# A change to a kernel

A Trainium2 kernel in raw Bass. Each change is traced through the code before it is run; then its result is given, and at the end why.

## The inputs

From the reference program:

~~~python
D_MODEL = 2048
BATCH = 1
SEQ = 256
DEPTH = 1
DEC_BATCH = 8
DEC_SEQ = 1
PAST_LEN = 2048
PAGE_SIZE = 128
CONV_WIDTH = D_MODEL // 2
RET_WIDTH = D_MODEL - CONV_WIDTH
RET_HEADS = 8
RET_HEAD_DIM = RET_WIDTH // RET_HEADS
CONV_K = 3
RET_CHUNK = 128
ROPE_BASE = 10000.0
IN_WIDTH = 3 * CONV_WIDTH + 4 * RET_WIDTH
PEER_HEADS = 8
PEER_NKEYS = 128
PEER_N = PEER_NKEYS * PEER_NKEYS
PEER_QDIM = 256
PEER_HALF = PEER_QDIM // 2
PEER_TOPK = 16
PEER_TOKEN_BLOCK = 128
EPS = 1e-6
GN_EPS = 1e-5
kernel_name = "hymba_conv_retention_peer_step"
_drawn_inputs = setup_inputs
def setup_inputs(seed: int = 0) -> dict:
    key = jax.random.key(seed)
    ks = jax.random.split(key, 16)
    f32 = jnp.float32
    nrm = lambda k, s, sc: jax.random.normal(k, s, f32) * sc
    return {
        'x_prompt': nrm(ks[0], (BATCH, SEQ, D_MODEL), 1.0),
        'x_sample': nrm(ks[1], (DEC_BATCH, DEC_SEQ, D_MODEL), 1.0),
        'state_conv': nrm(ks[2], (DEPTH, DEC_BATCH, CONV_K - 1, CONV_WIDTH), 1.0),
        'state_ret': nrm(ks[3], (DEPTH, DEC_BATCH, RET_HEADS, RET_HEAD_DIM, RET_HEAD_DIM), 1.0),
        'norm_mix_g': 1.0 + nrm(ks[4], (DEPTH, D_MODEL), 0.02),
        'w_in': nrm(ks[5], (DEPTH, D_MODEL, IN_WIDTH), D_MODEL ** -0.5),
        'conv_w': nrm(ks[6], (DEPTH, CONV_K, CONV_WIDTH), CONV_K ** -0.5),
        'ret_gn_g': 1.0 + nrm(ks[7], (DEPTH, RET_WIDTH), 0.02),
        'ret_gn_b': nrm(ks[8], (DEPTH, RET_WIDTH), 0.02),
        'w_out': nrm(ks[9], (DEPTH, D_MODEL, D_MODEL), D_MODEL ** -0.5),
        'norm_ffn_g': 1.0 + nrm(ks[10], (DEPTH, D_MODEL), 0.02),
        'peer_w_q': nrm(ks[11], (DEPTH, D_MODEL, PEER_HEADS * PEER_QDIM), D_MODEL ** -0.5),
        'peer_sub_keys': nrm(ks[12], (DEPTH, PEER_HEADS, 2, PEER_NKEYS, PEER_HALF), PEER_HALF ** -0.5),
        'peer_u': nrm(ks[13], (DEPTH, PEER_N, D_MODEL), D_MODEL ** -0.5),
        'peer_v': nrm(ks[14], (DEPTH, PEER_N, D_MODEL), PEER_HEADS ** -0.5),
        'norm_final_g': 1.0 + nrm(ks[15], (D_MODEL,), 0.02),
    }
def setup_inputs(seed=0):
    import zlib
    import numpy as np
    out = dict(_drawn_inputs(seed))
    spreads = {}
    factors = {'ret_gn_g': 11.877, 'ret_gn_b': 12.096, 'norm_final_g': 20.664, 'norm_ffn_g': 12.939}
    for name, (base, spread) in spreads.items():
        noise = np.random.default_rng([zlib.crc32(name.encode()), seed]).standard_normal(out[name].shape)
        drawn = base * np.exp(spread * noise) if base else spread * noise
        out[name] = __import__('jax').numpy.asarray(drawn.astype(out[name].dtype))
    for name, factor in factors.items():
        out[name] = (out[name] * factor).astype(out[name].dtype)
    return out
~~~

## The kernel

This version passes the check below. Parts that the changes do not touch are left out, as marked.

~~~python
from contextlib import ExitStack, contextmanager
import numpy as np
import concourse.bass as bass
from concourse import mybir
F32 = mybir.dt.float32
F32R = mybir.dt.float32r
U32 = mybir.dt.uint32
BF16 = mybir.dt.bfloat16
ALU = mybir.AluOpType
ACT = mybir.ActivationFunctionType
AX = mybir.AxisListType
P = 128
D = 2048
NPROMPT, NSAMPLE = 256, 8
T = NPROMPT + NSAMPLE
CH = D // P
HEADS = 8
HD = 128
PAST = 2048
NK, TOPK = 128, 16
SETS = 2 * HEADS
PICKS = HEADS * TOPK
EPS, GN_EPS = 1e-6, 1e-5
HALF = 8
HCOLS = HALF * P
# ... lines 26 to 31 stand in the diff
SPAN = 64
GB = 8
BATCHES = T // GB
STAGED = 3
BLOCKS = BATCHES // STAGED
QUAD = 4
QUADS = SPAN // QUAD
PARTS = 3
# ... lines 40 to 47 left out
W_MAIN = W_U0 + GROUP
TILES_ROUND = 2 * GROUP
# ... lines 50 to 87 left out
CHUNK_ORDER = [HEADS * part + h for h in range(HEADS) for part in (5, 4, 3, 6)] + \
              [HEADS * part + j for j in range(HEADS) for part in (2, 1, 0)]
CONSTS = {}
def layout_consts():
    at = 0
    for name, n in (("ones", P), ("ident", P), ("iota", P), ("cosq", T), ("sinq", T), ("cosk", T), ("sink", T),
                    ("decay", HEADS * P), ("xi", HEADS * P), ("zeta", HEADS), ("gchunk", HEADS),
                    ("gone", HEADS), ("diag", NSAMPLE), ("rows", 2 * TOPK)):
        CONSTS[name] = (at, n)
        at += n
    return at
NCONST = layout_consts()
KEEP = CONSTS["cosq"][0]
def shape_constants():
    f = np.float32
    c = np.zeros((P, NCONST), f)
    def put(name, v):
        at, n = CONSTS[name]
        c[:, at:at + n] = np.broadcast_to(np.asarray(v, f), (P, n))
    put("ones", 1.0)
# ... lines 108 to 129 left out
    at, n = CONSTS["diag"]
    c[0:STACK, at:at + n] = np.tile(np.eye(NSAMPLE), (STACK // NSAMPLE, 1))
    put("rows", ROW_STARTS + [0] + ROW_LENGTHS[:-1])
    return c
class Chain:
    def __init__(self, eng, sem):
        self.eng, self.sem, self.base, self.k = eng, sem, 0, 0
    def did(self, ins):
        ins.then_inc(self.sem, 1)
        self.k += 1
    def wait(self):
        self.eng.wait_ge(self.sem, self.base + self.k)
    @contextmanager
    def fori(self, lo, hi, per):
        base, k = self.base, self.k
        with self.eng.Fori(lo, hi) as i:
            self.base, self.k = base + k + (i - lo) * per, 0
            yield i
            assert self.k == per, f"{self.k} chained instructions in the loop's body, not {per}"
        self.base, self.k = base, k + (hi - lo) * per
def build(nc, halves, xT, conv_state, ret_state, norm_mix, conv_w, gn_g, gn_b, norm_ffn, keysT, norm_fin,
          consts, out_yT, out_conv, out_pret, out_sret):
    with ExitStack() as ctx:
        def sb(name, shape, dt=F32, scope=ctx):
            return scope.enter_context(nc.sbuf_tensor(name, shape, dt))
        def sem(name):
            return ctx.enter_context(nc.semaphore(name))
        raw = sb("raw", [P, RING, HALF, P])
        whi = sb("whi", [P, RING, HALF, P], F32R)
        wlo = sb("wlo", [P, RING, HALF, P], F32R)
        xhi = sb("xhi", [P, CH, T], F32R)
        xlo = sb("xlo", [P, CH, T], F32R)
        acc = sb("acc", [P, CH, T])
        keep = sb("keep", [P, KEEP])
        gains = sb("gains", [P, 3, CH])
        stats = sb("stats", [P, 3, T])
        meansq, rstd, newton = stats[:, 0], stats[:, 1], stats[:, 2]
        total = newton
        i1T = sb("i1T", [P, T, 2], BF16)
        i2T = sb("i2T", [P, T, 2], BF16)
        gate_parts = stats[:].rearrange("p a t -> p (a t)").bitcast(BF16)\
            .rearrange("p (n t d) -> p n t d", n=PARTS, d=2)
        iota16 = sb("iota16", [P, NK], BF16)
        pair = sb("pair", [P, 2, T])
        warm = sb("warm", [P, 4])
        r_tok = sb("r_tok", [P, 3])
        mix = ExitStack()
        xghi = sb("xghi", [P, CH, T], F32R, mix)
        xglo = sb("xglo", [P, CH, T], F32R, mix)
        tables = sb("tables", [P, NCONST - KEEP], F32, mix)
        vT = sb("vT", [P, T], F32, mix)
        kT = sb("kT", [P, T], F32, mix)
        qT = sb("qT", [P, T], F32, mix)
        swapped = sb("swapped", [P, T], F32, mix)
        rot = sb("rot", [P, T], F32, mix)
        v_tok = sb("v_tok", [P, 2, P], F32, mix)
# ... lines 186 to 209 left out
        rx = sb("rx", [P, T], F32, mix)
        rx2 = sb("rx2", [P, T], F32, mix)
        squares = sb("squares", [P, SQ_RING, T], F32, mix)
# ... lines 213 to 227 left out
        def carver(region):
            at = [0]
            def carve(*shape):
                n = int(np.prod(shape))
                at[0] += n
                assert at[0] <= ROUTE
                names = " ".join("abcd"[:len(shape)])
                return region[:, at[0] - n:at[0]].rearrange(f"p ({names}) -> p {names}",
# ... lines 236 to 282 left out
        bank = [ctx.enter_context(nc.psum_tensor(f"bank{b}", [P, 512], F32)) for b in range(8)]
        ones, ident, iota = (keep[:, CONSTS[n][0]:sum(CONSTS[n])] for n in ("ones", "ident", "iota"))
# ... lines 285 to 295 left out
        warm_set = sem("warm_set")
# ... lines 297 to 304 left out
        sq_ready = sem("sq_ready")
        sq_used = sem("sq_used")
        sq_summed = sem("sq_summed")
        sum_done = sem("sum_done")
        ms_ready = sem("ms_ready")
        root_ready = sem("root_ready")
# ... lines 311 to 352 left out
        y_out = sem("y_out")
        stored = sem("stored")
# ... lines 355 to 386 left out
        def _(sp):
            def x_block(c):
                sp.dma_start(acc[:, 4 * c:4 * c + 4, :], xT[:, 4 * c:4 * c + 4, :]).then_inc(x_in[c], 16)
            def first_half(s):
                sp.dma_start(raw[:, s], halves[s]).then_inc(raw_full[s], 16)
            sp.dma_start(gains[:, 0, :], norm_mix).then_inc(gain_in, 16)
# ... lines 393 to 399 left out
            sp.dma_start(keep[:], consts[:, 0:KEEP]).then_inc(keep_in, 16)
            first_half(3)
            def fetch(n, at):
                for s in range(RING):
                    sp.wait_ge(lo_done, n + s - (RING - 1))
                    sp.dma_start(raw[:, s], halves[at + s]).then_inc(raw_full[s], 16)
            turns = 2 * GROUP // RING
            with sp.Fori(1, 2 * (C_LEAD + GROUP) // RING) as r:
                fetch(r * RING, r * RING)
            with sp.Fori(1, LEAD) as g:
                for i in range(turns):
                    fetch(2 * (C_LEAD + g * GROUP) + i * RING, 2 * u_tile(g) + i * RING)
            with sp.Fori(0, MIXED) as g:
                n = 2 * (C_MAIN + g * TILES_ROUND)
                for i in range(turns):
                    fetch(n + i * RING, 2 * u_tile(g + LEAD) + i * RING)
                for i in range(turns):
                    fetch(n + 2 * GROUP + i * RING, 2 * v_tile(g) + i * RING)
            with sp.Fori(MIXED, GROUPS - 1) as g:
                for i in range(turns):
                    fetch(2 * (C_TAIL + (g - MIXED) * GROUP) + i * RING, 2 * v_tile(g) + i * RING)
# ... lines 421 to 430 stand in the diff
        def _(pool):
            pool.wait_ge(x_in[3], 16)
            pool.dma_start(tables[:], consts[:, KEEP:NCONST]).then_inc(consts_in, 16)
            for i, g in ((1, norm_ffn), (2, norm_fin)):
                pool.dma_start(gains[:, i, :], g).then_inc(consts_in, 16)
            pool.dma_start(gn[:, 0, :], gn_g).then_inc(consts_in, 16)
            pool.dma_start(gn[:, 1, :], gn_b).then_inc(consts_in, 16)
            pool.dma_start(cw[:], conv_w).then_inc(consts_in, 16)
# ... lines 439 to 456 left out
            at, n = CONSTS["rows"]
            pool.dma_start(rows_sb.rearrange("p n a -> p (n a)"), consts[:, at:at + n]).then_inc(keys_in, 16)
# ... lines 459 to 479 left out
        def _(act):
            def hi_half(r, off):
                s = off % RING
                act.wait_ge(raw_full[s], 16 * (r + off // RING + 1))
                if not (isinstance(r, int) and RING * r + off < RING):
                    act.wait_ge(half_used, RING * r + off - (RING - 1))
                nc.scalar.copy(whi[:, s], raw[:, s]).then_inc(hi_done, 1)
            def ahead(r, k):
                hi_half(r, 2 * k + 2)
                hi_half(r, 2 * k + 3)
            def tile_done(r, k):
                act.wait_ge(half_used, RING * r + 2 * k + 2)
            def squares_of(c, n, src):
                if not (isinstance(n, int) and n < CH + 2):
# ... lines 494 to 501 stand in the diff
                nc.scalar.copy(swapped[0:64], bank[k][64:128, 0:T])
                nc.scalar.copy(swapped[64:128], bank[k][0:64, 0:T]).then_inc(swap_ready, 1)
            def times_gains(i, c):
                nc.scalar.activation(xghi[:, c, :], acc[:, c, :], ACT.Identity, scale=gains[:, i, c:c + 1])\
                    .then_inc(xh_ready, 1)
            act.wait_ge(warm_set, 1)
            load_root(0)
            act.wait_ge(gain_in, 16)
            for c in range(CH):
                if c % 4 == 0:
                    act.wait_ge(x_in[c // 4], 16)
                times_gains(0, c)
                if c == 3:
                    hi_half(0, 0)
                if c == 11:
                    hi_half(0, 1)
            def first_squares():
# ... lines 519 to 532 stand in the diff
                tiles, att, norm = steps_of(h)
                if first:
                    first_squares()
                elif loads_tiles(h):
                    ahead(r, 0)
                if att:
                    act.wait_ge(turned, h)
                    nc.scalar.copy(v_tok[:], bank[4][:, 0:2 * P].rearrange("p (c e) -> p c e", c=2))
                    nc.scalar.copy(vs_tok[:], bank[4][0:STACK, 2 * P:3 * P]).then_inc(tok_ready, 1)
                if norm:
                    root(h)
# ... lines 544 to 566 left out
                if att:
                    act.wait_ge(dev_ready, h)
                    nc.scalar.activation(gnorm[:], dev[:], ACT.Square).then_inc(dsq_ready, 1)
# ... lines 570 to 580 left out
            for c in range(CH):
                ahead(r0, c)
                act.wait_ge(x1_ready, c + 1)
                squares_of(c, CH + c, acc[:, c, :])
                times_gains(1, c)
            samp_sets = samp.rearrange("p h c k -> p (h c) k")
            def scores_out(j, b):
# ... lines 588 to 592 left out
                for t in range(2):
                    nc.scalar.activation(sc[:, b, t], bank[4 + b][:, t * NK:(t + 1) * NK], ACT.Identity,
                                         scale=r_tok[:, t:t + 1])
                nc.scalar.activation(samp_sets[0:NSAMPLE, bass.ds(j, 1)],
                                     bank[4 + b][0:NSAMPLE, 2 * NK:3 * NK].unsqueeze(1), ACT.Identity,
                                     scale=r_tok[0:NSAMPLE, 2:3]).then_inc(sc_ready, 1)
            r0 = W_Q // 2
            act.wait_ge(keys_in, 32)
            def query_tiles(i):
                for k in range(4):
# ... lines 603 to 609 stand in the diff
                    nc.scalar.copy(qs[:, k % 2], bank[k][:, 0:T]).then_inc(q_ready, 1)
                    if not (first and k == 0):
                        scores_out(i * 4 + k - 1, (k - 1) % 2)
                    act.wait_ge(x2_ready, i * 4 + k + 1)
                    nc.scalar.copy(xhi[:, bass.ds(i * 4 + k, 1), :], pair[:, k % 2].unsqueeze(1)).then_inc(x2h_ready, 1)
            query_tiles(0)
            with act.Fori(1, SETS // 4) as i:
                query_tiles(i)
            scores_out(SETS - 1, (SETS - 1) % 2)
            def gelu_out(r, k, g):
                tile_done(r, k)
                b = k % BANKS
                nc.scalar.activation(hid[:, slot_of(g, k)], bank[b][:, 0:T].unsqueeze(1), ACT.Gelu)\
# ... lines 623 to 678 left out
                v_round(g, (g - MIXED) % 2)
            load_root(2)
            r = C_TAIL // 2 + (GROUPS - 1 - MIXED) * (GROUP // 2)
            for c in range(CH):
                if c % 2 == 0 and c // 2 < GROUP - 1:
                    ahead(r, c // 2)
                act.wait_ge(bank_free[c % BANKS],
                            FREED_TAIL + (GROUPS - 1 - MIXED) * (CH // BANKS) + c // BANKS + 1)
# ... lines 687 to 693 stand in the diff
                s = off % RING
                pe.wait_ge(lo_done, RING * r + off + 1)
                for c in range(HALF):
                    for sem_, need in (waits[c] if c in waits else ()):
                        pe.wait_ge(sem_, need)
                    nc.tensor.matmul(out, whi[:, s, c], mh[c], start=start and c == 0, stop=False)
                    nc.tensor.matmul(out, whi[:, s, c], ml[c], start=False, stop=False)
                    mm = nc.tensor.matmul(out, wlo[:, s, c], mh[c], start=False, stop=stop and c == HALF - 1)
                mm.then_inc(half_used, 1)
            def out_free(o4, off):
                if o4 is None or isinstance(o4, int) and BANKS * o4 + off < BANKS:
                    return
                pe.wait_ge(bank_free[off % BANKS], o4 + off // BANKS)
            def tile(r, k, o4, off, hi_, lo_, waits=({}, {}), between=None):
                out_free(o4, off)
                b = bank[off % BANKS][:, 0:T]
                half(r, 2 * k, b, [hi_[:, c, :] for c in range(HALF)], [lo_[:, c, :] for c in range(HALF)],
                     True, False, waits[0])
                if between:
                    between()
                half(r, 2 * k + 1, b, [hi_[:, HALF + c, :] for c in range(HALF)],
                     [lo_[:, HALF + c, :] for c in range(HALF)], False, True, waits[1])
# ... lines 716 to 725 stand in the diff
            def stacked(parts):
                return parts[:].rearrange("p a b s -> p (a b s)").bitcast(F32)
            def turn(p):
                pe.wait_ge(bank_free[0], p + 1)
                pe.wait_ge(rot_ready, 2 * p + 2)
                for t in range(2):
                    nc.tensor.transpose(bank[4][:, t * P:(t + 1) * P], vT[:, t * P:(t + 1) * P], ident)
                pe.wait_ge(v_parts_ready, p + 1)
                nc.tensor.transpose(bank[4][0:STACK, 2 * P:3 * P], stacked(v_parts), ident)
                for t in range(2):
                    nc.tensor.transpose(bank[5][:, t * P:(t + 1) * P], kT[:, t * P:(t + 1) * P], ident)
                pe.wait_ge(k_parts_ready, p + 1)
                nc.tensor.transpose(bank[5][0:STACK, 2 * P:3 * P], stacked(k_parts), ident)
                for t in range(2):
                    mm = nc.tensor.matmul(bank[6][:, t * P:(t + 1) * P], kT[:, t * P:(t + 1) * P],
                                          qT[:, t * P:(t + 1) * P], start=True, stop=True)
# ... lines 742 to 748 stand in the diff
                    nc.tensor.matmul(bank[7][:, t * P:(t + 1) * P], k_tok[:, t], v_tok[:, t], start=True, stop=True)
                for t in range(2):
                    mm = nc.tensor.matmul(bank[4 + t][:], ks_tok[:], v_diag[:, 4 * t:4 * t + 4, :],
                                          start=True, stop=True)
                mm.then_inc(st_done, 1)
            def outputs(p):
                pe.wait_ge(s1_ready, p + 1)
                nc.tensor.matmul(bank[6][:, 0:P], v_tok[:, 0], scored[:, 0], start=True, stop=True)
# ... lines 757 to 759 left out
                for b in range(NSAMPLE):
                    mm = nc.tensor.matmul(bank[6][:, NPROMPT + b:NPROMPT + b + 1], s_new[:, b],
                                          qT[:, NPROMPT + b:NPROMPT + b + 1], start=True, stop=True)
                mm.then_inc(o_done, 1)
            def mean(p):
                pe.wait_ge(o_ready, p + 1)
                nc.tensor.matmul(bank[7][:, 0:T], ones, oT[:], start=True, stop=True).then_inc(mean_done, 1)
            def variance(p):
                pe.wait_ge(dsq_ready, p + 1)
                nc.tensor.matmul(bank[7][:, 0:T], ones, gnorm[:], start=True, stop=True).then_inc(var_done, 1)
            def head(h):
                r, first = h * 2, isinstance(h, int) and h == 0
                tiles, att, _ = steps_of(h)
                for k, part in enumerate((turn, states, outputs, mean)):
                    if att:
                        part(h - 1)
# ... lines 776 to 789 left out
            def out_tiles(i):
                first = isinstance(i, int) and i == 0
                for k in range(4):
                    w = ({}, {})
                    if first and k == 0:
                        w = tuple({c: [(y_ready, y_turn(s * HALF + c) + 1)] for c in range(HALF)} for s in range(2))
# ... lines 796 to 801 left out
            def score(j, b):
# ... lines 803 to 805 left out
                for t, (t0, n) in enumerate(TOK):
                    mm = nc.tensor.matmul(bank[4 + b][0:n, t * NK:(t + 1) * NK], qs[:, b, t0:t0 + n],
                                          keys_sb[:, j, :], start=True, stop=True)
                mm.then_inc(sc_done, 1)
            def query_tiles(i):
                first = isinstance(i, int) and i == 0
                for k in range(4):
# ... lines 813 to 819 left out
                    half(r, 2 * k, b, [xghi[:, c, :] for c in range(HALF)], [xglo[:, c, :] for c in range(HALF)],
# ... lines 821 to 823 left out
                    else:
                        if first and k == 1:
                            pe.wait_ge(x2_ready, 1)
                            for t, (t0, n) in enumerate(TOK):
                                mm = nc.tensor.matmul(bank[7][0:n, t:t + 1], rstd[:, t0:t0 + n], ident[:, 0:1],
                                                      start=True, stop=True)
                            mm.then_inc(r_turned, 1)
                            pe.wait_ge(keys_in, 32)
                        score(i * 4 + k - 1, (k - 1) % 2)
                    half(r, 2 * k + 1, b, [xghi[:, HALF + c, :] for c in range(HALF)],
                         [xglo[:, HALF + c, :] for c in range(HALF)], False, True, w[1])
# ... lines 835 to 838 left out
            def batch(n, e):
# ... lines 840 to 842 left out
                for t in range(GB):
                    o = bank[4 + e][:, t * SPAN:(t + 1) * SPAN]
                    for part in range(PARTS):
                        mm = nc.tensor.matmul(o, onehot2[:, e, t], gated1[:, e, part, t],
                                              start=part == 0, stop=part == PARTS - 1)
                mm.then_inc(gb_used, 1)
            for k in range(GROUP):
                if k < BANKS:
                    pe.wait_ge(q_ready, SETS - BANKS + k + 1)
                    b = bank[k][:, 0:T]
                    for s in range(2):
                        w = {c: [(norm_ready, CH + s * HALF + c + 1)] for c in range(HALF)} if k == 0 else {}
                        half(C_LEAD // 2, 2 * k + s, b, [xhi[:, s * HALF + c, :] for c in range(HALF)],
                             [xlo[:, s * HALF + c, :] for c in range(HALF)], s == 0, s == 1, w)
# ... lines 857 to 866 left out
            for b, src in ((4, pick1), (5, pick2), (6, pgate)):
                for t, (t0, n) in enumerate(TOK):
                    flat = src[:, t].rearrange("p h k -> p (h k)")
                    mm = nc.tensor.transpose(bank[b][:, t0:t0 + n], flat[0:n], ident[0:n, 0:n])
            mm.then_inc(picks_turned, 1)
# ... lines 872 to 875 left out
            def v_tiles(r, k0, o4, off0, g, buf, hook):
                w_hi, w_lo = expanded(buf)
                for k in range(GROUP):
                    for s in range(2):
                        off = off0 + 2 * k + s
                        out_free(o4, off)
                        w = {0: [(w_ready, (g + 1) * GROUP)]} if k == 0 and s == 0 else {}
                        half(r, 2 * (k0 + k) + s, bank[off % BANKS][:, 0:T], [w_hi[:, c] for c in range(GROUP)],
# ... lines 884 to 897 left out
                        lambda k: None)
            for g in range(MIXED):
                rounds(g)
            for g in range(MIXED, GROUPS):
                v_round(g, (g - MIXED) % 2)
            sum_over_partitions(3)
        @block.vector
        def _(dve):
            v = nc.vector
            ch = Chain(dve, dve_step)
            v.memset(warm[:, 0:1], 1.0).then_inc(warm_set, 1)
            def lo_half(r, off):
                s = off % RING
                dve.wait_ge(hi_done, RING * r + off + 1)
                v.tensor_tensor(wlo[:, s], raw[:, s], whi[:, s].bitcast(F32), ALU.subtract).then_inc(lo_done, 1)
            def ahead(r, k):
                lo_half(r, 2 * k + 2)
                lo_half(r, 2 * k + 3)
            def tile_done(r, k):
                dve.wait_ge(half_used, RING * r + 2 * k + 2)
            def mean_square(scale, eps, src, need):
# ... lines 919 to 933 stand in the diff
                ins = v.scalar_tensor_tensor(out=xglo[:, c, :], in0=acc[:, c, :], scalar=gains[:, i, c:c + 1],
                                             in1=xghi[:, c, :].bitcast(F32), op0=ALU.mult, op1=ALU.subtract)
                if c % 2:
                    ins.then_inc(norm_ready, 1)
            for c in range(CH):
                times_gains_low(0, c)
                if c == 3:
                    lo_half(0, 0)
                if c == 11:
                    lo_half(0, 1)
# ... lines 944 to 963 stand in the diff
                ch.did(v.tensor_tensor(four, four, rx[:].unsqueeze(1).to_broadcast([P, 4, T]), ALU.mult))
                ch.wait()
            def rotate(dst, b, cos, sin, n):
                dve.wait_ge(swap_ready, n + 1)
                if not (isinstance(n, int) and n == 0):
                    dve.wait_ge(rot_ready, n)
                v.tensor_tensor(dst[:], bank[b][:, 0:T], table(cos), ALU.mult).then_inc(bank_free[b], 1)
                ch.did(v.tensor_tensor(rot[:], swapped[:], table(sin), ALU.mult))
                ch.wait()
                v.tensor_tensor(dst[:], dst[:], rot[:], ALU.add).then_inc(rot_ready, 1)
            def of_head(name, p, n=1):
                return table(name)[:, bass.ds(p * n, n)]
            def attention_in(p):
                dve.wait_ge(turned, p + 1)
                v.tensor_scalar(k_tok[:], bank[5][:, 0:2 * P].rearrange("p (c e) -> p c e", c=2),
                                of_head("zeta", p), None, ALU.mult)
                v.tensor_copy(ks_tok[:], bank[5][0:STACK, 2 * P:3 * P])
                v.tensor_tensor(scored[:], bank[6][:, 0:2 * P].rearrange("p (c e) -> p c e", c=2),
                                of_head("decay", p, P).unsqueeze(1).to_broadcast([P, 2, P]), ALU.mult)
                v.tensor_tensor(qx[:], qT[:, P:2 * P], of_head("xi", p, P), ALU.mult)
                dve.wait_ge(tok_ready, p + 1)
                v.tensor_tensor(v_diag[:], vs_tok[:].unsqueeze(1).to_broadcast([STACK, NSAMPLE, P]),
                                table("diag")[0:STACK].unsqueeze(2).to_broadcast([STACK, NSAMPLE, P]),
                                ALU.mult).then_inc(att_ready, 1)
            def new_states(p):
# ... lines 989 to 992 left out
                v.scalar_tensor_tensor(out=state2[:], in0=state1[:], scalar=of_head("gchunk", p),
                                       in1=bank[7][:, P:2 * P], op0=ALU.mult, op1=ALU.add)
                dve.wait_ge(s_in, (p + 1) * 16)
                for t in range(2):
                    last = v.scalar_tensor_tensor(
                        out=s_new[:, 4 * t:4 * t + 4, :], in0=s_old[:, 4 * t:4 * t + 4, :],
                        scalar=of_head("gone", p), in1=bank[4 + t][:].rearrange("p (b e) -> p b e", b=4),
                        op0=ALU.mult, op1=ALU.add)
                last.then_inc(snew_ready, 1)
            def deviation(p):
                dve.wait_ge(o_ready, p + 1)
                dve.wait_ge(mean_done, p + 1)
                v.scalar_tensor_tensor(out=dev[:], in0=bank[7][:, 0:T], scalar=-1.0 / HD, in1=oT[:],
                                       op0=ALU.mult, op1=ALU.add).then_inc(dev_ready, 1)
            def normed(p):
                reciprocal_root(p + 2)
                if not (isinstance(p, int) and p == 0):
                    dve.wait_ge(y_ready, y_turn(p) if isinstance(p, int) else p)
                ch.did(v.tensor_tensor(yv[:], dev[:], rstd, ALU.mult))
                ch.wait()
                ch.did(v.tensor_scalar(yv[:], yv[:], gn[:, 0, bass.ds(p, 1)], gn[:, 1, bass.ds(p, 1)],
                                       ALU.mult, ALU.add))
                ch.wait()
                dve.wait_ge(silu_done, p + 1)
                ch.did(v.tensor_tensor(yv[:], yv[:], silu[:], ALU.mult))
                split_y(p)
            def parts_of(x, hi, lo, ready):
                twice = x[:, NPROMPT:T].unsqueeze(1).to_broadcast([P, 2, NSAMPLE])
                ch.did(v.tensor_copy(hi, twice))
                ch.wait()
                v.tensor_tensor(lo, twice, hi.bitcast(F32), ALU.subtract).then_inc(ready, 1)
            def values_out(h):
                tile_done(h * 2, 0)
                v.tensor_tensor(vT[:], bank[0][:, 0:T], rx[:], ALU.mult).then_inc(bank_free[0], 1)
                dve.wait_ge(bank_free[0], h + 1)
                parts_of(vT, v_parts[:, :, 0], v_parts[:, :, 1], v_parts_ready)
            def gates_out(p):
                dve.wait_ge(half_used, RING * (p * 2) + 2 * BANKS)
                v.tensor_tensor(silu[:], bank[3][:, 0:T], rx[:], ALU.mult).then_inc(bank_free[3], 1)
            def head(h):
# ... lines 1033 to 1039 left out
                if norm:
                    mean_square(1.0 / HD, GN_EPS, bank[7][:, 0:T], [(var_done, h - 1)])
# ... lines 1042 to 1064 left out
                if tiles:
                    tile_done(r, 2)
                    rotate(qT, 2, "cosq", "sinq", h * 2 + 1)
                    if first:
                        ahead(r, 3)
                        ch.did(v.tensor_tensor(rx2[:], rx[:], rx[:], ALU.mult))
                if att:
                    deviation(h - 1)
            def split_y(c):
                ch.wait()
                ch.did(v.tensor_copy(xhi[:, bass.ds(c, 1), :], yv[:].unsqueeze(1)))
                ch.wait()
                v.tensor_tensor(xlo[:, bass.ds(c, 1), :], yv[:].unsqueeze(1),
# ... lines 1078 to 1084 stand in the diff
                    ahead(W_CONV // 2, k)
            def channel(c):
                r, o4, j = W_CONV // 2, W_CONV // BANKS, c
                sel = bass.ds(c, 1)
                conv_ahead(3 * j)
                dve.wait_ge(y_ready, y_turn(HEADS + c))
                ch.did(v.tensor_copy(us[:, 0:2, :], sconv[:, sel].rearrange("p c a b -> p (c a) b")))
                conv_ahead(3 * j + 1)
                bh, bc, bb = ((3 * j + n) % BANKS for n in range(3))
                tile_done(r, 3 * j)
                v.tensor_tensor(hcs[:], bank[bh][:, 0:T], rx2[:], ALU.mult).then_inc(bank_free[bh], 1)
                tile_done(r, 3 * j + 1)
                dve.wait_ge(bank_free[bh], o4 + (3 * j) // BANKS + 1)
                ch.did(v.tensor_tensor(us[:, 2, :], bank[bc][:, NPROMPT:T], hcs[:, NPROMPT:T], ALU.mult))
                v.tensor_tensor(up[:, 2:], bank[bc][:, 0:NPROMPT], hcs[:, 0:NPROMPT], ALU.mult)\
                    .then_inc(bank_free[bc], 1)
                dve.wait_ge(bank_free[bc], o4 + (3 * j + 1) // BANKS + 1)
                ch.wait()
# ... lines 1103 to 1106 left out
                v.tensor_scalar(yv[:, 0:NPROMPT], up[:, 0:NPROMPT], taps[0], None, ALU.mult)
                ch.did(v.tensor_scalar(yv[:, NPROMPT:], us[:, 0, :], taps[0], None, ALU.mult))
                for n in range(1, 3):
                    ch.wait()
                    v.scalar_tensor_tensor(out=yv[:, 0:NPROMPT], in0=up[:, n:n + NPROMPT], scalar=taps[n],
                                           in1=yv[:, 0:NPROMPT], op0=ALU.mult, op1=ALU.add)
                    ch.did(v.scalar_tensor_tensor(out=yv[:, NPROMPT:], in0=us[:, n, :], scalar=taps[n],
                                                  in1=yv[:, NPROMPT:], op0=ALU.mult, op1=ALU.add))
                conv_ahead(3 * j + 2)
                tile_done(r, 3 * j + 2)
                ch.wait()
                v.tensor_tensor(yv[:], yv[:], bank[bb][:, 0:T], ALU.mult).then_inc(bank_free[bb], 1)
                dve.wait_ge(bank_free[bb], o4 + (3 * j + 2) // BANKS + 1)
                ch.did(v.tensor_tensor(yv[:], yv[:], rx[:], ALU.mult))
# ... lines 1121 to 1124 left out
            mean_square(1.0 / HD, GN_EPS, bank[7][:, 0:T], [(var_done, HEADS)])
# ... lines 1126 to 1129 left out
            for c in range(CH):
                ahead(W_OUT // 2, c)
                tile_done(W_OUT // 2, c)
                v.tensor_tensor(acc[:, c, :], bank[c % BANKS][:, 0:T], acc[:, c, :], ALU.add).then_inc(x1_ready, 1)
                if c:
                    add_square(c - 1, CH + c - 1, pair[:, (c - 1) % 2])
                    times_gains_low(1, c - 1)
            add_square(CH - 1, 2 * CH - 1, pair[:, 1])
            times_gains_low(1, CH - 1)
            def x2_product(n, e):
# ... lines 1140 to 1142 left out
                v.scalar_tensor_tensor(out=pair[:, e:e + 1], in0=acc[:, c, :],
                                       scalar=gains[:, 1, c], in1=rstd.unsqueeze(1),
                                       op0=ALU.mult, op1=ALU.mult).then_inc(x2_ready, 1)
            def x2_low(n, e):
                dve.wait_ge(x2h_ready, n + 1)
                c = bass.ds(n, 1)
                v.tensor_tensor(xlo[:, c, :], pair[:, e:e + 1], xhi[:, c, :].bitcast(F32), ALU.subtract)\
                    .then_inc(norm_ready, 1)
            def hold():
                ch.wait()
# ... lines 1153 to 1180 left out
            def top_set(j, b, k, step=no_step):
# ... lines 1182 to 1184 left out
                ch.wait()
# ... lines 1186 to 1190 left out
                heads = bass.ds(i * 2, 2)
                for t in range(2):
                    b4 = best4[:, t].rearrange("p (h c) k -> p h c k", c=2)
                    i4 = idx4[:, t].rearrange("p (h c) k -> p h c k", c=2)
                    v.tensor_copy(sval[:, t, heads], b4)
                    last = v.tensor_copy(sidx[:, t, heads], i4)
                ch.did(last)
            def query_tiles(i):
# ... lines 1199 to 1206 stand in the diff
                    x2_low(i * 4 + k - 1, (k - 1) % 2)
                    if isinstance(i, int) and k == 1:
                        dve.wait_ge(r_turned, 1)
                        v.tensor_copy(r_tok[:, 0:2], bank[7][:, 0:2])
                        v.tensor_copy(r_tok[0:NSAMPLE, 2:3], bank[7][0:NSAMPLE, 2:3]).then_inc(r_tok_ready, 1)
                    top_set(i * 4 + k - 1, (k - 1) % 2, (k - 1) % 4)
                    if k == 0:
                        keep_sets(i - 1)
            query_tiles(0)
            with ch.fori(1, SETS // 4, 4 * 3 + 1) as i:
# ... lines 1217 to 1221 left out
            ch.wait()
            pace()
            def sums(out, lists, middle):
                first, second = lists
                at = 0
                for a0, na, nb in RECTS:
                    shape = middle + [na, nb]
                    k = len(middle)
                    place = (slice(None),) * k
                    o = out[place + (slice(at, at + na * nb),)]
                    o = o.rearrange("p (a b) -> p a b", a=na) if k == 1 else o.rearrange("p h (a b) -> p h a b", a=na)
                    last = v.tensor_tensor(o, first[place + (slice(a0, a0 + na),)].unsqueeze(k + 1).to_broadcast(shape),
                                           second[place + (slice(0, nb),)].unsqueeze(k).to_broadcast(shape), ALU.add)
                    at += na * nb
                return last
            def compare(n, m, with_, op):
                shape = [n, m * TOPK, TOPK // 2, 2]
                return v.tensor_tensor(marks[0:n, 0:m * TOPK * TOPK].rearrange("p (q a d) -> p q a d", a=TOPK // 2, d=2),
                                       twin[0:n, 0:m * TOPK].unsqueeze(2).to_broadcast(shape),
                                       with_[0:n].rearrange("p (a d) -> p a d", d=2).unsqueeze(1).to_broadcast(shape),
                                       op)
            def marked_sum(out, n, m, values, step):
                def view(x):
                    return x[0:n, 0:m * TOPK * TOPK].rearrange("p (m k a) -> p m k a", k=TOPK, a=TOPK)
                ch.did(v.tensor_tensor(view(marked), view(marks), values.to_broadcast([n, m, TOPK, TOPK]), ALU.mult))
                step()
                ch.wait()
                ch.did(v.tensor_reduce(out, view(marked), AX.X, ALU.add))
                ch.wait()
            def decode(n, m, places, ids1, ids2, out1, out2, step=no_step):
                def lists(x):
                    return x[0:n, 0:m * TOPK].rearrange("p (m a) -> p m a", a=TOPK)
                def pairs(x):
                    return x.rearrange("p m k -> p (m k)").unsqueeze(2).to_broadcast([n, m * TOPK, 2])
# ... lines 1256 to 1259 left out
                ch.wait()
                ch.did(compare(n, m, rows16[:, 0], ALU.is_ge))
                ch.wait()
                marked_sum(out1, n, m, lists(keys1).unsqueeze(2), step)
                marked_sum(row_of[0:n, 0:m], n, m, rows16[0:n, 1].unsqueeze(1).unsqueeze(1), step)
                step()
                ch.did(v.tensor_tensor(twin[0:n, 0:m * TOPK], pairs(places), pairs(row_of[0:n, 0:m]), ALU.subtract))
                ch.wait()
                ch.did(compare(n, m, iota16[:, 0:TOPK], ALU.is_equal))
                ch.wait()
                marked_sum(out2, n, m, lists(keys2).unsqueeze(2), step)
# ... lines 1271 to 1276 left out
            def route(h):
                sel = slice(h, h + 1)
                ch.wait()
                ch.did(v.tensor_copy(cand1.unsqueeze(2), cand[:, :, sel]))
# ... lines 1281 to 1283 left out
                ch.wait()
                v.tensor_copy(pickv[:, 0:2, sel], pval.unsqueeze(2))
                ch.did(v.tensor_copy(places[:, :, sel], ppos.unsqueeze(2)))
# ... lines 1287 to 1295 left out
            ch.wait()
# ... lines 1297 to 1302 left out
            ch.wait()
            ch.did(v.tensor_copy(pkplaces[0:n, 0], pkpos[0:n]))
            ch.wait()
# ... lines 1306 to 1312 left out
            ch.wait()
            dve.wait_ge(unpacked_in, 16 * HEADS)
            for n, t in ROWS:
                nt = t.stop - t.start
                last = v.tensor_tensor(pshift[0:n, t], pickv[0:n, t],
                                       pickv[0:n, t, :, 0:1].to_broadcast([n, nt, HEADS, TOPK]), ALU.subtract)
# ... lines 1319 to 1330 left out
            for n, t in ROWS:
                last = v.tensor_reduce(ptotal[0:n, t], pexp[0:n, t], AX.X, ALU.add)
            ch.did(last)
            ch.wait()
# ... lines 1335 to 1337 left out
            ch.wait()
            for n, t in ROWS:
                nt = t.stop - t.start
                last = v.tensor_tensor(pgate[0:n, t], pexp[0:n, t],
                                       precip[0:n, t].unsqueeze(3).to_broadcast([n, nt, HEADS, TOPK]), ALU.mult)
# ... lines 1343 to 1346 left out
            def twice(x):
                return x.unsqueeze(2).to_broadcast([P, T, 2])
# ... lines 1349 to 1351 left out
            ch.wait()
            ch.did(v.tensor_tensor(gate_rest[:, 0], bank[6][:, 0:T], gate_parts[:, 0, :, 0], ALU.subtract))
            ch.wait()
            ch.did(v.tensor_copy(gate_parts[:, 1], twice(gate_rest[:, 0])))
            ch.wait()
            ch.did(v.tensor_tensor(gate_parts[:, 2], twice(gate_rest[:, 0]), gate_parts[:, 1], ALU.subtract))
            ch.wait()
            def batch_in(n):
# ... lines 1360 to 1364 left out
                def equal(out, ids, picks, k):
                    shape = [P, GB, k // 2, 2]
                    return v.tensor_tensor(out.rearrange("p t (a d) -> p t a d", d=2),
                                           ids.rearrange("p (a d) -> p a d", d=2).unsqueeze(1).to_broadcast(shape),
                                           picks[:, tokens_of(b)].unsqueeze(2).to_broadcast(shape), ALU.is_equal)
                ch.did(equal(onehot1[:], iota16[:, half * SPAN:(half + 1) * SPAN], i1T, SPAN))
                equal(onehot2[:, e], iota16[:], i2T, P)
                ch.wait()
                shape = [P, GB, SPAN // 2, 2]
                for part in range(PARTS):
                    last = v.tensor_tensor(gated1[:, e, part].rearrange("p t (a d) -> p t a d", d=2),
                                           onehot1[:].rearrange("p t (a d) -> p t a d", d=2),
                                           gate_parts[:, part, tokens_of(b)].unsqueeze(2).to_broadcast(shape),
                                           ALU.mult)
# ... lines 1379 to 1388 left out
            def weigh(g, j, buf):
                if j < QUAD:
                    for k in (2 * j, 2 * j + 1):
# ... lines 1392 to 1397 left out
                        v.tensor_tensor(one, one, here[:, k // QUAD, :, k % QUAD], ALU.mult).then_inc(gt_ready, 1)
# ... lines 1399 to 1404 left out
            def add_out(r, k, off, j):
                dve.wait_ge(half_used, RING * r + 2 * k + j % 2 + 1)
                v.tensor_tensor(acc[:, j, :], bank[off % BANKS][:, 0:T], acc[:, j, :], ALU.add)\
                    .then_inc(bank_free[off % BANKS], 1)
# ... lines 1409 to 1441 left out
                rounds(g)
            for g in range(MIXED, GROUPS - 1):
                v_round(g, (g - MIXED) % 2)
            r = C_TAIL // 2 + (GROUPS - 1 - MIXED) * (GROUP // 2)
            for k in range(GROUP):
                if k < GROUP - 1:
                    ahead(r, k)
                for j in (2 * k, 2 * k + 1):
# ... lines 1450 to 1462 stand in the diff
    from concourse.bass_utils import run_bass_kernel_spmd
    a = np.asarray
    f = np.float32
    def tiles_of(w, order):
        n_in, n_out = w.shape
        return w.reshape(n_in // P, P, n_out // P, P)[order].transpose(2, 1, 0, 3)
    win = tiles_of(a(w_in)[0], np.arange(CH))
    wout = tiles_of(a(w_out)[0], np.r_[HEADS:2 * HEADS, 0:HEADS])
# ... lines 1471 to 1473 left out
    halves = np.empty((2 * TILES, P, HALF, P), f)
    def put(tile, block):
        n = block.shape[0]
        halves[2 * tile:2 * (tile + n)].reshape(n, 2, P, HALF, P)[:] = \
            block.reshape(n, P, 2, HALF, P).transpose(0, 2, 1, 3, 4)
# ... lines 1479 to 1482 left out
    for g in range(GROUPS):
        at = W_MAIN + g * TILES_ROUND
        if g < GROUPS - 1:
            put(at, u[(g + 1) * GROUP:(g + 2) * GROUP])
            at += GROUP
        put(at, vv[g].reshape(GROUP, P, 2 * GROUP, P))
# ... lines 1489 to 1512 left out
    y = r["yT"].transpose(2, 1, 0).reshape(T, D)
# ... lines 1514 to 1518 left out
~~~

## The check

Each version is built for the chip and then run in the instruction-level simulator with its race detector on. The run must end, and the outputs must be finite and agree with the reference within bounds. A version can fail by a data race, a semaphore race, a deadlock, NaN or inf, wrong values, a read of memory that it has not written, or a refusal by the build. The simulator fills memory that was never written with NaN and refuses most reads of bytes that still belong to an earlier tile. The race detector takes semaphore waits and drains, with what follows from them, as order. Queue order serves between TensorE's matmuls and transposes, except in the row-tile case below; on another engine it does not order a compute instruction's write after an earlier compute instruction's read, whatever the distance. It also counts as data races, when nothing orders them, two engines on one PSUM bank and 32-partition quadrant, reads included; two matmuls from different row tiles of one tiling mode into one bank and quadrant; and two Pool instructions in which different Q7 cores both read or both write the same 16 partitions, the cores being counted from each operand's start partition. A wait on an engine's compute instruction covers its earlier compute instructions. Most reads of SBUF or PSUM bytes last written under another tensor's name are refused, padding included.

## Change 1, to the kernel above

~~~diff
--- before.py
+++ after.py
@@ -26,6 +26,7 @@
 RING = 4
 BANKS = 4
 SQ_RING = 4
+FINAL = ((0, 4), (4, 4), (8, 4), (12, 2), (14, 1), (15, 1))
 STACK = 4 * NSAMPLE
 GROUP = 8
 GROUPS = NK // GROUP
@@ -421,10 +422,10 @@
             g = GROUPS - 1
             for i in range(turns):
                 fetch(2 * (C_TAIL + (g - MIXED) * GROUP) + i * RING, 2 * v_tile(g) + i * RING)
-            for b in range(CH // 2):
+            for b, (c, n) in enumerate(FINAL):
                 sp.wait_ge(y_out, b + 1)
-                sp.dma_start(out_yT[:, 2 * b:2 * b + 2, :], acc[:, 2 * b:2 * b + 2, :]).then_inc(stored, 16)
-            sp.wait_ge(stored, CH // 2 * 16)
+                sp.dma_start(out_yT[:, c:c + n, :], acc[:, c:c + n, :]).then_inc(stored, 16)
+            sp.wait_ge(stored, len(FINAL) * 16)
             sp.wait_ge(conv_stored, 16)
             sp.wait_ge(st_stored, 32 * HEADS)
         @block.gpsimd
@@ -494,8 +495,12 @@
                     act.wait_ge(sq_used, n - 1)
                 nc.scalar.activation(pair[:, c % 2], src, ACT.Square).then_inc(sq_ready, 1)
             def root(n):
-                act.wait_ge(ms_ready, n)
+                act.wait_ge(ms_ready, n - 1)
                 nc.scalar.activation(rstd, meansq, ACT.Abs_reciprocal_sqrt).then_inc(root_ready, 1)
+            def root_of_sum(n):
+                act.wait_ge(sum_done, n)
+                nc.scalar.activation(rstd, bank[7][:, 0:T], ACT.Abs_reciprocal_sqrt, scale=1.0 / D)\
+                    .then_inc(root_ready, 1)
             def load_root(n):
                 nc.scalar.activation(warm[:, n + 1:n + 2], warm[:, 0:1], ACT.Abs_reciprocal_sqrt)
             def swap(k):
@@ -519,14 +524,16 @@
                 hi_half(0, 2)
                 hi_half(0, 3)
                 for c in range(CH):
-                    if c >= SQ_RING:
+                    if c >= SQ_RING + 2:
                         act.wait_ge(sq_used, c - SQ_RING + 1)
-                    nc.scalar.activation(squares[:, c % SQ_RING], acc[:, c, :], ACT.Square).then_inc(sq_ready, 1)
+                    place = squares[:, c % SQ_RING] if c > 1 else pair[:, c]
+                    nc.scalar.activation(place, acc[:, c, :], ACT.Square).then_inc(sq_ready, 1)
                     if c == HALF - 1:
                         hi_half(0, 4)
-                for off in (5, 6, 7):
+                for off in (5, 6):
                     hi_half(0, off)
-                root(1)
+                root_of_sum(1)
+                hi_half(0, 7)
                 ahead(0, 3)
             def head(h):
                 r, first = h * 2, isinstance(h, int) and h == 0
@@ -603,7 +610,7 @@
                     ahead(r0 + i * 2, k)
                     first = isinstance(i, int) and i == 0
                     if first and k == 0:
-                        root(HEADS + 2)
+                        root_of_sum(2)
                     tile_done(r0 + i * 2, k)
                     if not (first and k < 2):
                         act.wait_ge(sc_done, i * 4 + k - 1)
@@ -687,7 +694,7 @@
                 squares_of(c, 2 * CH + c, acc[:, c, :])
                 nc.scalar.activation(acc[:, c, :], acc[:, c, :], ACT.Identity, scale=gains[:, 2, c:c + 1])\
                     .then_inc(y_scaled, 1)
-            root(HEADS + 3)
+            root_of_sum(3)
         @block.tensor
         def _(pe):
             def half(r, off, out, mh, ml, start, stop, waits=()):
@@ -716,10 +723,13 @@
             def sum_over_partitions(n):
                 if n == 1:
                     pe.wait_ge(keep_in, 16)
-                    pe.wait_ge(sq_used, CH)
-                else:
-                    pe.wait_ge(sq_used, n * CH)
-                nc.tensor.matmul(bank[7][:, 0:T], ones, total, start=True, stop=True).then_inc(sum_done, 1)
+                pe.wait_ge(sq_used, n * CH - (n == 3))
+                parts = {1: (pair[:, 0], pair[:, 1]), 2: (total,), 3: (total, pair[:, 1])}[n]
+                for i, part in enumerate(parts):
+                    if n == 3 and i:
+                        pe.wait_ge(sq_ready, 3 * CH)
+                    mm = nc.tensor.matmul(bank[7][:, 0:T], ones, part, start=i == 0, stop=i == len(parts) - 1)
+                mm.then_inc(sum_done, 1)
             def norm_waits(base):
                 return tuple({c: [(norm_ready, base + (s * HALF + c) // 2 + 1)] for c in range(0, HALF, 2)}
                              for s in range(2))
@@ -742,7 +752,7 @@
                 mm.then_inc(turned, 1)
             def states(p):
                 if not (isinstance(p, int) and p == 0):
-                    pe.wait_ge(ms_ready, p + 1)
+                    pe.wait_ge(ms_ready, p)
                 pe.wait_ge(tok_ready, p + 1)
                 pe.wait_ge(att_ready, p + 1)
                 for t in range(2):
@@ -919,15 +929,13 @@
                 for s_, n_ in need:
                     dve.wait_ge(s_, n_)
                 v.tensor_scalar(meansq, src, scale, eps, ALU.mult, ALU.add).then_inc(ms_ready, 1)
-            def reciprocal_root(n, out=rstd):
+            def reciprocal_root(n, out=rstd, mean=meansq, scale=1.0):
                 dve.wait_ge(root_ready, n)
-                ch.did(v.tensor_tensor(newton, rstd, rstd, ALU.mult))
-                ch.wait()
-                ch.did(v.tensor_tensor(newton, newton, meansq, ALU.mult))
-                ch.wait()
-                ch.did(v.tensor_scalar(newton, newton, -0.5, 1.5, ALU.mult, ALU.add))
-                ch.wait()
-                ch.did(v.tensor_tensor(out, rstd, newton, ALU.mult))
+                ch.did(v.scalar_tensor_tensor(out=newton, in0=rstd, scalar=-0.5 * scale, in1=mean, op0=ALU.mult, op1=ALU.mult))
+                ch.wait()
+                ch.did(v.tensor_tensor(newton, newton, rstd, ALU.mult))
+                ch.wait()
+                ch.did(v.scalar_tensor_tensor(out=out, in0=newton, scalar=1.5, in1=rstd, op0=ALU.add, op1=ALU.mult))
                 ch.wait()
             def times_gains_low(i, c):
                 dve.wait_ge(xh_ready, i * CH + c + 1)
@@ -944,20 +952,27 @@
             def add_square(c, n, of):
                 dve.wait_ge(sq_ready, n + 1)
                 if c == 0:
-                    v.tensor_copy(total, of).then_inc(sq_used, 1)
+                    v.tensor_scalar(total, of, EPS * D / P, None, ALU.add).then_inc(sq_used, 1)
                 else:
                     dve.wait_ge(sq_used, n)
                     v.tensor_tensor(total, total, of, ALU.add).then_inc(sq_used, 1)
             def first_norm():
-                for c in range(CH):
-                    add_square(c, c, squares[:, c % SQ_RING])
-                    if c == HALF - 1:
+                for c in range(2, CH, 2):
+                    dve.wait_ge(sq_ready, c + 2)
+                    if c > 2:
+                        dve.wait_ge(sq_used, c)
+                    two = squares[:, c % SQ_RING:c % SQ_RING + 2]
+                    if c == 2:
+                        v.scalar_tensor_tensor(out=pair[:], in0=pair[:], scalar=EPS * D / P / 2, in1=two,
+                                               op0=ALU.add, op1=ALU.add).then_inc(sq_used, 4)
+                    else:
+                        v.tensor_tensor(pair[:], pair[:], two, ALU.add).then_inc(sq_used, 2)
+                    if c == HALF - 2:
                         lo_half(0, 4)
                 lo_half(0, 5)
                 lo_half(0, 6)
-                mean_square(1.0 / D, EPS, bank[7][:, 0:T], [(sum_done, 1)])
+                reciprocal_root(1, rx[:], bank[7][:, 0:T], 1.0 / D)
                 lo_half(0, 7)
-                reciprocal_root(1, rx[:])
                 dve.wait_ge(consts_in, 16 * CONST_LOADS)
                 at = CONSTS["cosq"][0] - KEEP
                 four = tables[:, at:at + 4 * T].rearrange("p (n t) -> p n t", n=4)
@@ -1078,7 +1093,7 @@
                                 xhi[:, bass.ds(c, 1), :].bitcast(F32), ALU.subtract).then_inc(y_ready, 1)
             for h in range(2):
                 head(h)
-            with ch.fori(2, HEADS, 12) as h:
+            with ch.fori(2, HEADS, 11) as h:
                 head(h)
             def conv_ahead(k):
                 if k > BANKS:
@@ -1199,8 +1214,7 @@
                 for k in range(4):
                     ahead(W_Q // 2 + i * 2, k)
                     if isinstance(i, int) and k == 0:
-                        mean_square(1.0 / D, EPS, bank[7][:, 0:T], [(sum_done, 2)])
-                        reciprocal_root(HEADS + 2)
+                        reciprocal_root(HEADS + 2, rstd, bank[7][:, 0:T], 1.0 / D)
                         x2_product(0, 0)
                         continue
                     x2_product(i * 4 + k, k % 2)
@@ -1450,13 +1464,11 @@
                     add_out(r, k, j, j)
                     if j:
                         add_square(j - 1, 2 * CH + j - 1, pair[:, (j - 1) % 2])
-            add_square(CH - 1, 3 * CH - 1, pair[:, 1])
-            mean_square(1.0 / D, EPS, bank[7][:, 0:T], [(sum_done, 3)])
-            reciprocal_root(HEADS + 3)
+            reciprocal_root(HEADS + 3, rstd, bank[7][:, 0:T], 1.0 / D)
             dve.wait_ge(y_scaled, CH)
-            for b in range(CH // 2):
-                two = acc[:, 2 * b:2 * b + 2, :]
-                v.tensor_tensor(two, two, rstd.unsqueeze(1).to_broadcast([P, 2, T]), ALU.mult).then_inc(y_out, 1)
+            for c, n in FINAL:
+                part = acc[:, c:c + n, :]
+                v.tensor_tensor(part, part, rstd.unsqueeze(1).to_broadcast([P, n, T]), ALU.mult).then_inc(y_out, 1)
 def kernel(x_prompt, x_sample, state_conv, state_ret, norm_mix_g, w_in, conv_w, ret_gn_g, ret_gn_b, w_out,
            norm_ffn_g, peer_w_q, peer_sub_keys, peer_u, peer_v, norm_final_g):
     import concourse.bacc as bacc
~~~

### Trace

1. The hunks, in order.
- `FINAL` replaces eight output pairs with six pieces of `acc`. It touches `y_out` and `stored`.
- `root(n)` waits on `ms_ready` one lower. `root_of_sum(n)` makes ACT read bank 7 after `sum_done`.
- `first_squares` puts c = 0, 1 in `pair`. `hi_half(0, 7)` moves behind the root.
- The query root and the last root use `root_of_sum`.
- `sum_over_partitions` gets new operands and thresholds, and `states` waits on `ms_ready` at p.
- `reciprocal_root` shrinks from four chained instructions to three, with a choice of `mean` and `scale`.
- `add_square` adds epsilon at c = 0. `first_norm` adds two chunks per trip into `pair`, with increments of 4 and 2 on `sq_used`.
- The loop count goes from 12 to 11. Three `mean_square` calls and the last `add_square` go.

2. Pieces: (0,4), (4,4), (8,4), (12,2), (14,1), (15,1) cover chunks 0 to 15 once. DVE increments `y_out` six times; SP waits for 1 to 6. `stored` ends at 6*16 = 96, which is `len(FINAL) * 16`. Each multiply follows `dve.wait_ge(y_scaled, CH)`, so ACT's scaling of `acc` is finished.

3. Is a slot of `squares` overwritten while being read? ACT writes c = 2, 3, 4, 5 into slots 2, 3, 0, 1, all fresh. For c = 6 it waits for `sq_used` at 3; the first DVE trip, which reads slots 2 and 3, takes the count from 0 to 4. For c = 8 it waits for 5; trip c = 4 gives 6 after reading slots 0 and 1. For c = 15 it waits for 12, slot 3 having been read with chunk 11 in trip c = 10, which gives 4 + 2*4 = 12. Trip c = 14 ends at 16. The ring is covered throughout.

4. Are both halves of `pair` written before the first read? Trip c = 2 waits for `sq_ready` at 4, so chunks 0 and 1 in `pair` and 2 and 3 in `squares` are complete. Each later trip waits `sq_used` at c before reading and rewriting `pair`: 4 at c = 4, 6 at c = 6, 14 at c = 14. Those are the totals after the previous trip. PE waits for 16, then adds `pair[:, 0]` and `pair[:, 1]` in one accumulation group, start on the first and stop on the second. ACT next writes `pair` at n = 16, 17 without a `sq_used` wait, but it has passed `sum_done` at 1, which covers PE's reads and DVE's writes.

5. Do increments of 4 and 2 fit a compute semaphore? The Trainium skill's overview says compute semaphores increment by 1, in contrast to DMA's 16. It does not show a refusal of a larger immediate. Every waiter uses greater-or-equal and needs only the bytes covered at the jump, so a jump is harmless to order. Some doubt about the builder remains.

6. Epsilon: two halves each get EPS*D/P/2 per partition; 128 ones sum to EPS*D, and 1/D gives mean + EPS. In norms 2 and 3 the c = 0 `tensor_scalar` adds EPS*D/P once to `total`. The new Newton form is newton = -0.5*scale*rstd*mean, times rstd, then (newton + 1.5)*rstd. That equals the old product, with scale 1/D for the raw sum and 1 for heads.

7. Operands: the first Newton instruction reads `rstd` in SBUF and bank 7, only one PSUM input, which the PSUM page allows VectorE. ACT reads PSUM in fp32, also allowed. All start at partition 0.

8. Could bank 7 be touched by two engines at once? The chain is PE matmul, `sum_done`, ACT root, `root_ready`, DVE read. The next PE write after norm 1 is `states(0)`, behind `att_ready` from DVE after that read and `tok_ready` from ACT. After norm 2 it is the `r_turned` matmul, behind `x2_ready`, incremented after `ch.wait()` in `reciprocal_root`. After norm 3 nothing printed writes it. The readers are serial too, so even ACT against DVE does not collide.

9. Do the counts of `ms_ready` still match? The first norm no longer increments it. Head p's `mean_square` now makes it p + 1; in `head(h)` with p = h - 2 that is h - 1, exactly `root(h)`'s threshold. `states(p)` needs head p - 1's read of bank 7 finished, count p, which is the new wait. `root_ready` remains 1 + p + 1 = h for `reciprocal_root(p + 2)`; with eight heads it is 9, then 10 and 11, matching HEADS + 2 and HEADS + 3. The call for the last head is left out.

10. Chain count: each body of `fori(2, HEADS, ...)` holds one `normed`, and `reciprocal_root` lost one `did`, so 12 becomes 11. The other calls lie outside loops, where `k` is counted as issued.

11. Can moving the eighth half deadlock? DVE now waits `root_ready` before `lo_half(0, 7)`; ACT waits `sum_done` before `hi_half(0, 7)`. PE's exact place for the sum is left out. The old DVE already waited `sum_done` before `lo_half(0, 7)`, so the sum cannot stand behind the half at offset 7. Halves 4 to 6 still precede both new waits: `hi_half(0, 4)` follows square 7, which needs `sq_used` 4; DVE's trip c = 6 needs `sq_ready` 8, then half 4. `hi_half(0, 5)` and `(0, 6)` need `half_used` 2 and 3, and the sum needs only `keep_in` and `sq_used`. No cycle appears.

12. Last norm: `add_square` runs for j - 1 = 0 to 14, taking `sq_used` from 32 to 47. PE waits for 3*16 - 1 = 47, multiplies `total`, waits `sq_ready` 48, then multiplies `pair[:, 1]`, chunk 15. ACT's n = 47 write waits for 46, meaning chunk 13's read of that slot is over. No chunk is lost or doubled, and all 16 enter.

13. Does ACT's last `rstd` write meet `gate_parts`, which shares `stats`? The removed `ms_ready` wait gave that order; now PE's wait at 47 covers DVE's earlier gate reads, and `sum_done` carries it to ACT. DVE overwrites `newton`, alias of `total`, only after `root_ready`, hence after PE read it. The same path covers norm 2's `rstd` write against the last `normed` reads. `meansq` is not read in these norms, so its missing write is harmless.

14. The riskiest access is ACT and DVE reading the partition sum directly in bank 7; `sum_done`, then `root_ready`, then the chain wait close it. The remaining doubts are the larger compute increments and PE lines left out. The forecast is a pass.

Verdict before the run: it passes the check (chance of passing: 88 in 100).

### Result

The version passed the check. It also gave the right result on a Trainium2 chip.

## Why change 1 passed

A near version failed with a data race:

~~~text
PsumBankConflict: PSUM bank conflict (core 0): DVE READ(bank7) and the earlier Activation READ(bank7) both use PSUM bank 7, partitions 0-31, and nothing orders them: the earlier instruction is Activation instruction #41 and engine DVE is only synchronized with Activation instructions through #40.
Prior Instruction I-1025 : ACT Activation wait:S[sum_done]>=1 out=[dt.float32@stats_set+264:[[792, 128], [1, 264]]] in=[dt.float32@bank7_set:[[512, 128], [1, 264]], dt.float32@eps_set:[[1, 128], [1, 1]], 0.00048828125, 0] func=ActivationFunctionType.Abs_reciprocal_sqrt  update:S[root_ready]++1
[cut]
~~~

From that version to this one (the hunks that bear on the fault; 5 others are left out):

~~~diff
--- before.py
+++ after.py
@@ -497,9 +496,9 @@
                 nc.scalar.activation(pair[:, c % 2], src, ACT.Square).then_inc(sq_ready, 1)
             def root(n):
-                act.wait_ge(ms_ready, n)
+                act.wait_ge(ms_ready, n - 1)
                 nc.scalar.activation(rstd, meansq, ACT.Abs_reciprocal_sqrt).then_inc(root_ready, 1)
             def root_of_sum(n):
                 act.wait_ge(sum_done, n)
-                nc.scalar.activation(rstd, bank[7][:, 0:T], ACT.Abs_reciprocal_sqrt, bias=eps[:], scale=1.0 / D)\
+                nc.scalar.activation(rstd, bank[7][:, 0:T], ACT.Abs_reciprocal_sqrt, scale=1.0 / D)\
                     .then_inc(root_ready, 1)
             def load_root(n):
@@ -932,7 +930,7 @@
                     dve.wait_ge(s_, n_)
                 v.tensor_scalar(meansq, src, scale, eps, ALU.mult, ALU.add).then_inc(ms_ready, 1)
-            def reciprocal_root(n, out=rstd):
+            def reciprocal_root(n, out=rstd, mean=meansq, scale=1.0):
                 dve.wait_ge(root_ready, n)
-                ch.did(v.scalar_tensor_tensor(out=newton, in0=rstd, scalar=-0.5, in1=meansq, op0=ALU.mult, op1=ALU.mult))
+                ch.did(v.scalar_tensor_tensor(out=newton, in0=rstd, scalar=-0.5 * scale, in1=mean, op0=ALU.mult, op1=ALU.mult))
                 ch.wait()
                 ch.did(v.tensor_tensor(newton, newton, rstd, ALU.mult))
@@ -964,12 +962,15 @@
                     if c > 2:
                         dve.wait_ge(sq_used, c)
-                    at = c % SQ_RING
-                    v.tensor_tensor(pair[:], pair[:], squares[:, at:at + 2], ALU.add).then_inc(sq_used, 2 if c > 2 else 4)
+                    two = squares[:, c % SQ_RING:c % SQ_RING + 2]
+                    if c == 2:
+                        v.scalar_tensor_tensor(out=pair[:], in0=pair[:], scalar=EPS * D / P / 2, in1=two,
+                                               op0=ALU.add, op1=ALU.add).then_inc(sq_used, 4)
+                    else:
+                        v.tensor_tensor(pair[:], pair[:], two, ALU.add).then_inc(sq_used, 2)
                     if c == HALF - 2:
                         lo_half(0, 4)
                 lo_half(0, 5)
                 lo_half(0, 6)
-                mean_square(1.0 / D, EPS, bank[7][:, 0:T], [(sum_done, 1)])
-                reciprocal_root(1, rx[:])
+                reciprocal_root(1, rx[:], bank[7][:, 0:T], 1.0 / D)
                 lo_half(0, 7)
                 dve.wait_ge(consts_in, 16 * CONST_LOADS)
@@ -1214,6 +1215,5 @@
                     ahead(W_Q // 2 + i * 2, k)
                     if isinstance(i, int) and k == 0:
-                        mean_square(1.0 / D, EPS, bank[7][:, 0:T], [(sum_done, 2)])
-                        reciprocal_root(HEADS + 2)
+                        reciprocal_root(HEADS + 2, rstd, bank[7][:, 0:T], 1.0 / D)
                         x2_product(0, 0)
                         continue
@@ -1465,6 +1465,5 @@
                     if j:
                         add_square(j - 1, 2 * CH + j - 1, pair[:, (j - 1) % 2])
-            mean_square(1.0 / D, EPS, bank[7][:, 0:T], [(sum_done, 3)])
-            reciprocal_root(HEADS + 3)
+            reciprocal_root(HEADS + 3, rstd, bank[7][:, 0:T], 1.0 / D)
             dve.wait_ge(y_scaled, CH)
             for c, n in FINAL:
~~~

The easiest place to break is bank 7 after the partition sum, because ACT and DVE both read it. `root_of_sum` makes ACT read `bank[7][:, 0:T]` once `sum_done` is reached. `reciprocal_root` then has DVE read the same bank as `mean`, and its first line, `dve.wait_ge(root_ready, n)`, is met only by the increment attached to that ACT instruction. The two reads are therefore serial.

The near version kept `mean_square(1.0 / D, EPS, bank[7][:, 0:T], [(sum_done, 1)])`. There DVE and ACT both started on `sum_done`, and nothing ordered one read against the other.

The message names the ACT side: bank 7, `wait:S[sum_done]>=1`, Activation instruction #41, with DVE synchronized only through #40. The part of it shown does not name the DVE instruction; the `mean_square` of `first_norm` is the likely one. The calls for sums 2 and 3 had the same shape, and this version removes them too.

The deciding rule is stated by the check, by the message and by the Trainium skill's PSUM page: two engines may not use one bank and quadrant at once, reads included. With the `meansq` step gone, epsilon enters through `total` or `pair`, so the bank holds all that the Newton step needs.

The trace in hindsight. The forecast was right. Step 8 decided it: it set out the chain from matmul through `sum_done`, ACT root and `root_ready` to the DVE read, and asked whether ACT and DVE reads could collide.

Step 5's doubt about increments of 4 and 2 is settled: the build and the chip accepted them. Step 11 rested partly on the unprinted place of PE's sum and argued from the old DVE order. Step 10's single `normed` per loop body and step 9's call for the last head also rested on left-out lines; the pass agrees with all three.

To carry over. When a change lets a second engine read a PSUM bank directly, check that each later reader is ordered after the earlier reader's own completion, by a wait on it or by what follows from other waits, and not only after the matmul whose result both read, since two engines' reads of one bank and quadrant conflict when nothing orders them.
